# A change to a kernel

A Trainium2 kernel in raw Bass. Each change is traced through the code before it is run; then its result is given, and at the end why.

## The inputs

From the reference program:

~~~python
D_MODEL = 1024
BATCH = 1
SEQ = 512
DEPTH = 1
N_META = 16
ATT_HEADS = 8
ATT_KV_HEADS = 2
ATT_HEAD_DIM = 64
ATT_REP = ATT_HEADS // ATT_KV_HEADS
WINDOW = 128
BLOCK = 128
GLA_HEADS = 4
GLA_DK = 64
GLA_DV = 128
GLA_RANK = 16
GLA_TAU = 16.0
GLA_CHUNK = 64
N_DIR = 2
ATT_WIDTH = ATT_HEADS * ATT_HEAD_DIM
ATT_KV_WIDTH = ATT_KV_HEADS * ATT_HEAD_DIM
GLA_QK_WIDTH = GLA_HEADS * GLA_DK
GLA_WIDTH = GLA_HEADS * GLA_DV
MIX_WIDTH = ATT_WIDTH + GLA_WIDTH
PROJ_WIDTHS = (ATT_WIDTH, ATT_KV_WIDTH, ATT_KV_WIDTH, GLA_QK_WIDTH, GLA_QK_WIDTH, GLA_WIDTH, GLA_WIDTH, N_DIR * GLA_RANK)
IN_WIDTH = sum(PROJ_WIDTHS)
SPLIT_POINTS = tuple(int(v) for v in np.cumsum(PROJ_WIDTHS)[:-1])
D_FF = 2816
LN_EPS = 1e-5
DN_ALPHA = (2.0 * DEPTH) ** 0.25
DN_BETA = (8.0 * DEPTH) ** -0.25
kernel_name = "hymba_swa_gla_macaron_deepnorm_encoder"
_drawn_inputs = setup_inputs
def setup_inputs(seed: int = 0) -> dict:
    key = jax.random.key(seed)
    ks = jax.random.split(key, 24)
    nrm = jax.random.normal
    f32 = jnp.float32
    def gain(k, shape):
        return 1.0 + 0.02 * nrm(k, shape, f32)
    def small(k, shape, s=0.02):
        return s * nrm(k, shape, f32)
    return {
        'x': nrm(ks[0], (BATCH, SEQ, D_MODEL), f32),
        'meta_tokens': nrm(ks[1], (N_META, D_MODEL), f32),
        'ln_in_g': gain(ks[2], (D_MODEL,)),
        'ln_in_b': small(ks[3], (D_MODEL,)),
        'ffn1_ln_g': gain(ks[4], (DEPTH, D_MODEL)),
        'ffn1_ln_b': small(ks[5], (DEPTH, D_MODEL)),
        'ffn1_w_gate': nrm(ks[6], (DEPTH, D_MODEL, D_FF), f32) * D_MODEL ** -0.5,
        'ffn1_w_up': nrm(ks[7], (DEPTH, D_MODEL, D_FF), f32) * D_MODEL ** -0.5,
        'ffn1_w_down': nrm(ks[8], (DEPTH, D_FF, D_MODEL), f32) * (D_FF ** -0.5 * DN_BETA),
        'w_in': nrm(ks[9], (DEPTH, D_MODEL, IN_WIDTH), f32) * D_MODEL ** -0.5,
        'attn_sink': small(ks[10], (DEPTH, ATT_HEADS), 0.5),
        'gla_gate_w2': nrm(ks[11], (DEPTH, N_DIR, GLA_RANK, GLA_QK_WIDTH), f32) * GLA_RANK ** -0.5,
        'gla_gate_b': small(ks[12], (DEPTH, N_DIR, GLA_QK_WIDTH), 0.1),
        'gla_norm_g': gain(ks[13], (DEPTH, GLA_DV)),
        'w_out': nrm(ks[14], (DEPTH, MIX_WIDTH, D_MODEL), f32) * (MIX_WIDTH ** -0.5 * DN_BETA),
        'mix_ln_g': gain(ks[15], (DEPTH, D_MODEL)),
        'mix_ln_b': small(ks[16], (DEPTH, D_MODEL)),
        'ffn2_w_gate': nrm(ks[17], (DEPTH, D_MODEL, D_FF), f32) * D_MODEL ** -0.5,
        'ffn2_w_up': nrm(ks[18], (DEPTH, D_MODEL, D_FF), f32) * D_MODEL ** -0.5,
        'ffn2_w_down': nrm(ks[19], (DEPTH, D_FF, D_MODEL), f32) * (D_FF ** -0.5 * DN_BETA),
        'ffn2_ln_g': gain(ks[20], (DEPTH, D_MODEL)),
        'ffn2_ln_b': small(ks[21], (DEPTH, D_MODEL)),
    }
def setup_inputs(seed=0):
    import zlib
    import numpy as np
    out = dict(_drawn_inputs(seed))
    spreads = {}
    factors = {'attn_sink': 25.626,
     'gla_gate_b': 6.229,
     'gla_norm_g': 23.912,
     'mix_ln_g': 2.828,
     'mix_ln_b': 2.817,
     'ffn2_ln_g': 8.71,
     'ffn2_ln_b': 8.111}
    for name, (base, spread) in spreads.items():
        noise = np.random.default_rng([zlib.crc32(name.encode()), seed]).standard_normal(out[name].shape)
        drawn = base * np.exp(spread * noise) if base else spread * noise
        out[name] = __import__('jax').numpy.asarray(drawn.astype(out[name].dtype))
    for name, factor in factors.items():
        out[name] = (out[name] * factor).astype(out[name].dtype)
    return out
~~~

## The kernel

This version passes the check below. Parts that the changes do not touch are left out, as marked.

~~~python
import itertools
from contextlib import ExitStack
import numpy as np
import concourse.bass as bass
from concourse import mybir
F32 = mybir.dt.float32
F16 = mybir.dt.float16
I32 = mybir.dt.int32
ALU = mybir.AluOpType
ACT = mybir.ActivationFunctionType
AX = mybir.AxisListType
LARGEST = bass.bass_isa.ReduceOp.max
P = 128
D_MODEL, SEQ, N_META = 1024, 512, 16
T = SEQ + N_META
HALF = T // 2
KD = D_MODEL // P
D_FF = 2816
KF = D_FF // P
HEADS, GROUPS, DH = 8, 2, 64
REP = HEADS // GROUPS
WINDOW = BLOCK = 128
NB = SEQ // BLOCK
G_HEADS, DK, DV, RANK, TAU = 4, 64, 128, 16, 16.0
N_DIR = 2
PAIRS = G_HEADS * DK // P
CH = 88
NCH = T // CH
MID = CH // 2
EPS = 1e-5
ALPHA = 2.0 ** 0.25
NEG = -1e30
EXP_LIMIT = 40.0 * TAU
SINK_COL = N_META
# ... lines 35 to 39 left out
C_NORM = 64
C_GATE = 65
C_SINK = 69
N_PAR = C_SINK + HEADS
N_GU, N_DN = KF, KD
IN_COLS = [N_DIR * RANK + 2 * P] + [2 * P] * 8
N_IN, N_OUT = len(IN_COLS), KD // 2
GU = [0, N_GU + N_DN + N_IN + N_OUT]
DN = [GU[0] + N_GU, GU[1] + N_GU]
IN0 = DN[0] + N_DN
OUT0 = IN0 + N_IN
GU_COLS = 2 * KD * P
DN_COLS = KF * P
OUT_COLS = KD * 2 * P
SLOT = DN_COLS
N_CONST = 6
PRODUCTS = ((0, 0), (1, 0), (0, 1))
# ... lines 57 to 61 left out
HID, HID_B, MIX = [0, 3], [1, 4], 2
N_FOUND = 5
# ... lines 64 to 68 left out
NORM_STEPS = 6
# ... lines 70 to 72 left out
def build(nc, xT, params, rel_in, head_in, ident_in, masks_in, reset_in, w2_in,
          gate, up, down, w_in, w_out, out):
    with ExitStack() as ctx:
        def sb(name, shape, dt=F32):
            return ctx.enter_context(nc.sbuf_tensor(name, shape, dt))
        def sem(name):
            return ctx.enter_context(nc.semaphore(name))
        PS = ctx.enter_context(nc.psum_tensor("PS", [P, 8, 512], F32))
        H = sb("H", [P, KD, T])
        X = sb("X", [P, KD, T])
        xs = sb("xs", [P, 2, KD, T], F16)
        stage = sb("stage", [P, 2, SLOT])
        wsp = sb("wsp", [P, 2, 2, SLOT], F16)
        big = sb("big", [P, (KF + 2) * T])
# ... lines 87 to 109 left out
        hm = sb("hm", [P, N_FOUND])
        hall = sb("hall", [P, N_FOUND])
        hexp = sb("hexp", [P, N_FOUND], I32)
# ... lines 113 to 119 stand in the diff
        par = sb("par", [P, N_PAR])
        ident = sb("ident", [P, P])
# ... lines 122 to 130 left out
        arena = sb("arena", [P, 9616])
        pools = {"big": [big, 0, (KF + 2) * T], "arena": [arena, 0, 9616],
                 "X": [X[:, :, :].rearrange("p k t -> p (k t)"), 0, KD * T]}
        def part(pool, shape):
            buf, start, size = pools[pool]
            n = int(np.prod(shape[1:]))
            pools[pool][1] += n
            assert start + n <= size, (pool, start, n, size)
            ap = buf[0:shape[0], start:start + n]
            if len(shape) == 2:
                return ap
            names = "abcd"[:len(shape) - 1]
# ... lines 143 to 150 stand in the diff
        mark = pools["arena"][1]
        gqT = part("X", [P, PAIRS, T])
        gkT = part("X", [P, PAIRS, T])
        V = part("X", [P, PAIRS, N_DIR, T])
# ... lines 155 to 161 left out
        zT = part("big", [N_DIR * RANK, T])
        pools["big"][1] = mark_big
        state = [part(pool, [P, N_DIR, NCH, DV]) for pool in ("arena", "big")]
        a_dir = part("arena", [CH, 2, N_DIR * 2 * CH])
# ... lines 166 to 175 stand in the diff
        scores = tmp_a[:, :, :].rearrange("p a t -> p (a t)")[:, 0:2 * 402]
        scores2 = tmp_b[:, :, :].rearrange("p a t -> p (a t)")[:, 0:2 * 402]
        N_UNIT = NB * REP
        smin = sb("smin", [P, 2 * N_UNIT])
        ssum = sb("ssum", [P, 2 * N_UNIT])
        srec = sb("srec", [P, 2 * N_UNIT])
        def score_buf(n):
            return (scores, scores2)[n // 2 % 2].rearrange("p (a t) -> p a t", a=2)[:, n % 2, :]
# ... lines 184 to 187 left out
        ready0 = sem("ready0")
# ... lines 189 to 203 left out
        w_hi = sem("w_hi")
        w_ready = sem("w_ready")
# ... lines 206 to 212 left out
        h_step = sem("h_step")
        xf_done = sem("xf_done")
        hs_hi = sem("hs_hi")
# ... lines 216 to 224 stand in the diff
        res_a = sem("res_a")
        res_half = sem("res_half")
        res_done = sem("res_done")
        proj_ready = sem("proj_ready")
        proj_done = sem("proj_done")
# ... lines 230 to 254 left out
        o_done = sem("o_done")
        o_sq = sem("o_sq")
        o_ssum = sem("o_ssum")
        o_std = sem("o_std")
        o_rstd = sem("o_rstd")
        o_gated = sem("o_gated")
        o_final = sem("o_final")
# ... lines 262 to 264 left out
        q_scale = sem("q_scale")
        s_ready = sem("s_ready")
# ... lines 267 to 277 stand in the diff
        def pair(bank, rows=P):
            return PS[0:rows, bank:bank + 2, 0:HALF]
        def acc(late, bank):
            return PS[:, bank, 0:SEQ] if late else pair(bank)
        def tokens(late, ap):
            return ap[:, N_META:T] if late else halves(ap)
        def acc_half(late, bank, h):
            return PS[:, bank, h * SEQ // 2:(h + 1) * SEQ // 2] if late else PS[:, bank + h, 0:HALF]
        def w_view(slot, part, kt, cols):
            return wsp[:, slot, part, 0:kt * cols].rearrange("p (k n) -> p k n", k=kt)
        Z = N_DIR * RANK
        TILES = ([("z", 0, 0, 0)] + [("gk", i, 0, Z + P * i) for i in range(PAIRS)] + [("gq", i, 1, P * i) for i in range(PAIRS)]
                 + [("gv", i, 2 + i // NCH, 0) for i in range(2 * NCH)] + [("g", i, 4 + i // 2, P * (i % 2)) for i in range(G_HEADS)]
                 + [("aq", i, 6 + i // 2, P * (i % 2)) for i in range(REP)] + [("ak", 0, 8, 0), ("av", 0, 8, P)])
        GK, GQ, GV, GG, AQ, AK, AV = 1, 3, 5, 5 + 2 * NCH, 9 + 2 * NCH, 13 + 2 * NCH, 14 + 2 * NCH
        LAST_OF = [max(n for n, t in enumerate(TILES) if t[2] == c) for c in range(N_IN)]
        GATES = [(j, d) for j in range(PAIRS) for d in range(N_DIR)]
        UNITS = [(n, j) for n in range(NB) for j in range(REP)]
        def unit_keys(n):
            blocks = [b for b in (n - 1, n, n + 1) if 0 <= b < NB]
            lo, hi = SINK_COL + 1 + BLOCK * blocks[0], SINK_COL + 1 + BLOCK * (blocks[-1] + 1)
# ... lines 299 to 304 left out
        def unit_cols(u):
            return sum(hi - lo for lo, hi in unit_keys(UNITS[u][0])[0])
# ... lines 307 to 364 left out
        def _(pe):
            def sum_tiles(L):
                pe.wait_ge(x_summed, sums_before(L) + N_SUM)
                for h in range(2):
                    nc.tensor.matmul(PS[:, ln_bank(L, 0, h), 0:ln_width(L)], ones[:, :], x_sum[:, token_half(L, h)], start=True, stop=False)
# ... lines 370 to 459 left out
            def proj_start(n):
                pe.wait_ge(w_ready, IN0 + TILES[n][2] + 1)
                pe.wait_ge(proj_done, n + 1)
            def proj_products(n, dst, cols, lhs_is_x, ks=range(KD)):
                _, _, c, col = TILES[n]
                for k in ks:
                    for wp, xp in PRODUCTS:
                        w = w_view((IN0 + c) % 2, wp, KD, IN_COLS[c])[:, k, col:col + cols[0]]
                        x = xs[:, xp, k, cols[1]:cols[2]]
                        mm = nc.tensor.matmul(dst, x if lhs_is_x else w, w if lhs_is_x else x,
                                              start=k == 0 and wp + xp == 0, stop=k == KD - 1 and xp == 1)
                return mm
            def proj_tile(n):
# ... lines 473 to 475 left out
                if kind == "gv":
                    mm = proj_products(n, PS[0:CH, bank, 0:2 * P], (2 * P, CH * (i % NCH), CH * (i % NCH + 1)), True)
                else:
                    for h in range(2):
                        mm = proj_products(n, PS[:, bank + h, 0:HALF], (P, h * HALF, (h + 1) * HALF), False)
                mm.then_inc(proj_ready, 1)
# ... lines 482 to 487 stand in the diff
                    pe.wait_ge(proj_done, n + 2)
                    for t in range(2 * part, 2 * part + 2):
                        lo = N_META + BLOCK * t
                        mm = proj_products(n, PS[:, 0, P * t:P * (t + 1)], (P, lo, lo + BLOCK), True)
                    if part:
                        mm = proj_products(n, PS[0:N_META, 1, 0:P], (P, 0, N_META), True)
                else:
                    if part == 0:
                        proj_start(n)
                    mm = proj_products(n, PS[:, n % 2, 0:SEQ], (P, N_META, T), False, range(4 * part, 4 * part + 4))
                if part:
                    mm.then_inc(proj_ready, 1)
            def gates(q):
                j, d = GATES[q]
                if q == 0:
                    pe.wait_ge(const_loaded, 16 * N_CONST)
                    pe.wait_ge(proj_done, 2 + 1)
# ... lines 505 to 508 left out
                for h in range(2):
                    mm = nc.tensor.matmul(PS[:, bank + h, 0:HALF], w2[:, d, j * P:(j + 1) * P],
# ... lines 511 to 541 left out
            def a_scores(j, c):
# ... lines 543 to 549 left out
                for d in range(N_DIR):
                    for a in range(2):
                        rows = slice(DK * a, DK * (a + 1))
                        mm = nc.tensor.matmul(PS[0:CH, 2 + a, d * CH:(d + 1) * CH],
# ... lines 554 to 556 left out
            def outputs(j, c):
                n = j * NCH + c
                pe.wait_ge(a_done, n + 1)
                if n:
                    pe.wait_ge(o_done, n)
# ... lines 562 to 566 left out
                for a in range(2):
                    rows = slice(DK * a, DK * (a + 1))
                    dst = PS[:, 4 + a, 0:CH]
                    dirs = [d for d in range(N_DIR) if (c > 0 if d == 0 else c < NCH - 1)]
                    nc.tensor.matmul(dst, gv[:, c, (2 * j + a) * DV:(2 * j + a + 1) * DV],
                                     a_sum[:, n % 2, a * CH:(a + 1) * CH], start=True, stop=False)
                    for d in dirs:
                        step = c if d == 0 else NCH - 1 - c
# ... lines 575 to 580 stand in the diff
                    a_scores(j, c + 1)
            def mixer_projections():
# ... lines 583 to 622 left out
                gla_step(0, 5)
                proj_half(AQ, 1)
                gla_states(1, 1)
# ... lines 626 to 652 stand in the diff
                if h < 2:
                    pe.wait_ge(st_done, 2 * PAIRS * (NCH - 1))
                else:
                    pe.wait_ge(o_std, h - 1)
                mm = nc.tensor.matmul(PS[:, 6 + a, 0:SEQ], ones_dv[:, :], o_squares[j][:, a, N_META:T], start=True, stop=True)
                mm.then_inc(o_ssum, 1)
            def att_scores(u):
                n, j = UNITS[u]
                runs, _ = unit_keys(n)
                if u < 2:
                    pe.wait_ge(a_masked, PAIRS * NCH)
                    pe.wait_ge(proj_done, 2 + len(TILES))
                else:
                    pe.wait_ge(s_max, 2 * (u - 1))
                for g in range(GROUPS):
                    rows = slice(DH * g, DH * (g + 1))
                    q = qT[rows, j, N_META + BLOCK * n:N_META + BLOCK * (n + 1)]
                    dst = PS[:, 2 * (u % 2) + g, :]
                    col = 0
                    for lo, hi in runs:
                        mm = nc.tensor.matmul(dst[:, col:col + hi - lo], q, kT[rows, lo:hi], start=True, stop=True)
                        col += hi - lo
                mm.then_inc(s_ready, 1)
# ... lines 676 to 712 stand in the diff
            mixer_projections()
            att_scores(0)
            att_scores(1)
            for u in range(len(UNITS)):
# ... lines 717 to 729 stand in the diff
        @block.scalar
        def _(act):
            act.dma_start(par[:, :], params).then_inc(par_loaded, 16)
            def square(L, h, k):
# ... lines 734 to 737 left out
                nc.scalar.activation(squares[:, n % 4, 0:ln_width(L)], X[:, k, token_half(L, h)], ACT.Square).then_inc(squared, 1)
# ... lines 739 to 745 stand in the diff
                    if h == 0 and chunk_0 is not None:
                        split_hi(*chunk_0)
# ... lines 748 to 764 left out
            def split_hi(c, slot, cols):
                act.wait_ge(w_scale, 4 * c + 3)
                nc.scalar.activation(wsp[:, slot, 0, 0:cols], stage[:, slot, 0:cols], ACT.Copy,
                                     scale=wscale[:, slot:slot + 1]).then_inc(w_hi, 1)
# ... lines 769 to 869 left out
            def keys_out(j, cc):
# ... lines 871 to 874 left out
                nc.scalar.activation(kxT[:, 2 * cc:2 * cc + 2, :],
                                     PS[0:CH, 6 + n % 2, :].rearrange("p (s n) -> p s n", s=2), ACT.Copy).then_inc(kx_done, 1)
            def outputs_out(j, c):
                n = j * NCH + c
                act.wait_ge(o_ready, n + 1)
                nc.scalar.activation(chunk(gO[:, 2 * j:2 * j + 2, :], c), PS[:, 4:6, 0:CH], ACT.Copy).then_inc(o_done, 1)
            def projection_hi(i):
                split_hi(IN0 + i, (IN0 + i) % 2, KD * 2 * P)
            def mixer_projections():
                proj_out(0)
                proj_out(GK)
                proj_out(GK + 1)
                gates_abs(0)
                gates_abs(1)
                projection_hi(2)
# ... lines 890 to 901 stand in the diff
                proj_out(GV + NCH + 1)
                gates_abs(3)
                gates_ln(1)
                proj_out(GV + NCH + 2)
# ... lines 906 to 921 left out
                outputs_out(0, 2)
                keys_out(1, 1)
                outputs_out(0, 3)
# ... lines 925 to 954 stand in the diff
                    nc.scalar.activation(o_squares[j][:, a, N_META:T], gO[:, 2 * j + a, N_META:T], ACT.Square).then_inc(o_sq, 1)
            def norm_root(h):
                j, a = divmod(h, 2)
                act.wait_ge(o_ssum, h + 1)
                nc.scalar.activation(o_rms[j][:, a, N_META:T], PS[:, 6 + a, 0:SEQ], ACT.Sqrt,
                                     bias=eps[:, 0:1]).then_inc(o_std, 1)
            def att_exp(u):
                cols = unit_cols(u)
                for g in range(GROUPS):
                    i = 2 * u + g
                    act.wait_ge(s_max, i + 1)
                    p = score_buf(i)[:, 0:cols]
                    nc.scalar.activation(p, p, ACT.Exp, scale=-1.0, bias=smin[:, i:i + 1],
                                         accum_out=ssum[:, i:i + 1]).then_inc(p_exp, 1)
            def att_copy(u):
                n, j = UNITS[u]
# ... lines 971 to 982 stand in the diff
            act.dma_start(reset[:, :], reset_in).then_inc(const_loaded, 16)
# ... lines 984 to 991 left out
            for u in range(len(UNITS)):
# ... lines 993 to 1001 stand in the diff
                    act.wait_ge(res_ready, KD + 2 * n)
                split_hi(c, c % 2, OUT_COLS if n < N_OUT - 1 else GU_COLS)
# ... lines 1004 to 1007 left out
        def _(dve):
            def add_tile(L, n):
                dve.wait_ge(res_done, 2 + KD * (L - 1) + n + 1)
# ... lines 1011 to 1013 left out
                nc.vector.tensor_tensor(x_sum[:, t], X[:, 0, t] if n == 1 else x_sum[:, t], X[:, n, t], ALU.add).then_inc(x_summed, 1)
# ... lines 1015 to 1109 left out
            def back_scale(i, share):
                one = slice(i, i + 1)
                dve.wait_ge(h_all, i + 1)
                scale_of(hall[:, one], hexp[:, one], hneg[:, one], hscale[:, one], hinv[:, one], h_step, 4 * i)
                dve.wait_ge(h_step, 4 * i + 4)
                nc.vector.tensor_scalar(xinv[:, XF_FOUND + i:XF_FOUND + i + 1], hinv[:, one], share, None, ALU.mult).then_inc(xf_done, 1)
# ... lines 1116 to 1259 left out
            def mask_scores(j, c):
                n = j * NCH + c
                dve.wait_ge(a_ready, n + 1)
                both = a_dir[:, n % 2, :]
                nc.vector.tensor_tensor(both.rearrange("p (a d t) -> p a d t", d=2, a=2),
                                        PS[0:CH, 2:4, 0:2 * CH].rearrange("p a (d t) -> p a d t", d=2),
                                        masks[:, :, :].unsqueeze(1).to_broadcast([CH, 2, N_DIR, CH]),
                                        ALU.mult).then_inc(a_masked, 1)
                dve.wait_ge(a_masked, n + 1)
                if n >= 2:
                    dve.wait_ge(o_ready, n - 1)
                both = both.rearrange("p (a d t) -> p a d t", d=2, a=2)
                nc.vector.tensor_tensor(a_sum[:, n % 2, :].rearrange("p (a t) -> p a t", a=2), both[:, :, 0, :], both[:, :, 1, :],
                                        ALU.add).then_inc(a_done, 1)
            def projection_max(i):
                chunk_max(IN0 + i, (IN0 + i) % 2, (IN0 + i) // 2, KD * 2 * P)
            def projection_scale(i):
                c = IN0 + i
                if i == N_IN:
                    chunk_scale(c, c % 2)
                    return
                chunk_scale(c, c % 2, XF_INQ if i in (1, 6, 7) else XF_IN, 2 + LAST_OF[i - 2] + 1)
                for n, t in enumerate(TILES):
                    if t[0] == "aq" and t[2] == i:
                        dve.wait_ge(out_scale, c + 1)
                        nc.vector.tensor_tensor(qscale[:, t[1]:t[1] + 1], oscale[:, c % 2:c % 2 + 1], head[:, t[1]:t[1] + 1],
                                                ALU.mult).then_inc(q_scale, 1)
            def projection_lo(i):
                chunk_lo(IN0 + i, (IN0 + i) % 2, KD * 2 * P)
            def mixer_projections():
                projection_lo(1)
                sink_columns()
                projection_max(2)
                gate_floor(0)
# ... lines 1294 to 1307 stand in the diff
                decayed_inner(0, 1)
                gate_floor(2)
                projection_scale(4)
# ... lines 1311 to 1333 left out
                projection_lo(6)
                mask_scores(0, 4)
                decayed_inner(1, 1)
                mask_scores(0, 5)
# ... lines 1338 to 1369 stand in the diff
                if step == 0:
                    dve.wait_ge(o_sq, h + 1)
                    nc.vector.tensor_tensor(o, o, sg[:, h, N_META:T], ALU.mult).then_inc(o_gated, 1)
                elif step < 5:
                    dve.wait_ge(o_std, h + 1)
                    q = rms[:, (step - 1) * (SEQ // 4):step * (SEQ // 4)]
                    nc.vector.reciprocal(q, q).then_inc(o_rstd, 1)
                else:
# ... lines 1378 to 1387 stand in the diff
                dve.wait_ge(s_ready, u + 1)
                if u >= 2:
                    dve.wait_ge(pt_ready, 2 * (u - 1))
                for g in range(GROUPS):
# ... lines 1392 to 1398 left out
                    nc.vector.tensor_copy(rels[g][:, start + SINK_COL:start + SINK_COL + 1], sinks[:, h:h + 1]).then_inc(sink_set, 1)
                    dve.wait_ge(sink_set, 2 * u + g + 1)
# ... lines 1401 to 1424 stand in the diff
                                        apply_absolute_value=True).then_inc(b_max, 1)
                dve.wait_ge(b_all, 1)
                gain_bias = ball[:, :].rearrange("p (l v) -> p l v", v=2)
                nc.vector.scalar_tensor_tensor(bound[:, :], gain_bias[:, :, 0], D_MODEL ** 0.5, gain_bias[:, :, 1],
                                               ALU.mult, ALU.add).then_inc(b_step, 1)
# ... lines 1430 to 1432 left out
                nc.vector.tensor_scalar(xinv[:, XF_INQ:XF_INQ + 1], xinv[:, XF_IN:XF_IN + 1], DH ** -0.5, None,
                                        ALU.mult).then_inc(b_step, 1)
                for L in range(3):
                    nc.vector.tensor_scalar(par_s[:, 16 * L:16 * L + 16], par[:, 16 * L:16 * L + 16], xscale[:, L:L + 1], None,
                                            ALU.mult).then_inc(b_step, 1)
# ... lines 1438 to 1454 left out
            chunk_max(IN0 + 1, (IN0 + 1) % 2, (IN0 + 1) // 2, KD * 2 * P)
            layer_norm(1, (IN0 + 1, (IN0 + 1) % 2, XF_INQ))
            mixer_projections()
            dve.wait_ge(o_done, PAIRS * NCH)
# ... lines 1459 to 1484 stand in the diff
                out_scale_of(c, c % 2, XF_FOUND + MIX)
                last = n == N_OUT - 1
                cols = GU_COLS if last else OUT_COLS
# ... lines 1488 to 1500 left out
        def _(pool):
            nc.gpsimd.memset(ones[:, :], 1.0 / D_MODEL).then_inc(ready0, 1)
            nc.gpsimd.memset(ones_dv[:, :], 1.0 / DV).then_inc(ready0, 1)
# ... lines 1504 to 1509 stand in the diff
                pool.wait_ge(w_max, c + 1)
                nc.gpsimd.partition_all_reduce(call[:, c % 2:c % 2 + 1], cmax[:, c % 2:c % 2 + 1], P, LARGEST).then_inc(w_all, 1)
# ... lines 1512 to 1518 stand in the diff
            for f in range(2):
                for c in range(0 if f == 0 else OUT0 + 1, DN[f] + 2):
                    over_all(c)
                    if c == GU[f] + KF_A + 1:
                        over_all_h(HID[f], (KF + 2) * f + KF_A + 1)
                over_all_h(HID_B[f], (KF + 2) * (f + 1))
# ... lines 1525 to 1531 stand in the diff
    band = np.where(dist <= WINDOW, -dist, NEG).astype(np.float32)
    zeros = np.zeros((BLOCK, N_META + 1), np.float32)
    rel = np.concatenate([zeros, band, zeros, band[:, BLOCK:]], 1)
# ... lines 1535 to 1553 left out
    tokens = np.concatenate([meta_tokens, x[0]], 0)
    arrays = {"xT": kcols(tokens.T).reshape(P, KD, 2, HALF).transpose(2, 0, 1, 3).reshape(2, P, -1)}
    cols = [v.reshape(KD, P).T for v in (ln_in_g, ln_in_b, ffn1_ln_g, ffn1_ln_b, mix_ln_g, mix_ln_b, ffn2_ln_g, ffn2_ln_b)]
# ... lines 1557 to 1570 left out
    aq, ak, av, gq, gk, gv, gg, gz = [w_in[0][:, a:b] for a, b in zip(at[:-1], at[1:])]
# ... lines 1572 to 1595 left out
~~~

## The check

Each version is built for the chip and then run in the instruction-level simulator with its race detector on. The run must end, and the outputs must be finite and agree with the reference within bounds. A version can fail by a data race, a semaphore race, a deadlock, NaN or inf, wrong values, a read of memory that it has not written, or a refusal by the build. The simulator fills memory that was never written with NaN and refuses most reads of bytes that still belong to an earlier tile. The race detector takes semaphore waits and drains, with what follows from them, as order. Queue order serves between TensorE's matmuls and transposes, except in the row-tile case below; on another engine it does not order a compute instruction's write after an earlier compute instruction's read, whatever the distance. It also counts as data races, when nothing orders them, two engines on one PSUM bank and 32-partition quadrant, reads included; two matmuls from different row tiles of one tiling mode into one bank and quadrant; and two Pool instructions in which different Q7 cores both read or both write the same 16 partitions, the cores being counted from each operand's start partition. A wait on an engine's compute instruction covers its earlier compute instructions. Most reads of SBUF or PSUM bytes last written under another tensor's name are refused, padding included.

## Change 1, to the kernel above

~~~diff
--- before.py
+++ after.py
@@ -113,7 +113,8 @@
         hneg = sb("hneg", [P, N_FOUND], I32)
         hscale = sb("hscale", [P, N_FOUND])
         hinv = sb("hinv", [P, N_FOUND])
-        mmax = sb("mmax", [P, 1 + NB * REP])
+        mmax = sb("mmax", [P, G_HEADS + 2])
+        mbound = sb("mbound", [P, 4])
         ones = sb("ones", [P, P])
         ones_dv = sb("ones_dv", [P, P])
         eps = sb("eps", [P, 2])
@@ -143,8 +144,9 @@
             return ap.rearrange(f"p ({' '.join(names)}) -> p {' '.join(names)}",
                                 **{n: s for n, s in zip(names, shape[1:])})
         mix = part("big", [P, KD, T])
+        sg = part("big", [P, G_HEADS, T])
+        mark_gv = pools["big"][1]
         gv = part("big", [CH, NCH, G_HEADS * DV])
-        sg = part("big", [P, G_HEADS, T])
         kT = sb("kT", [P, KEYS])
         qT = part("arena", [P, REP, T])
         av = part("arena", [P, NB + 1, P])
@@ -166,10 +168,10 @@
         a_sum = part("arena", [CH, 2, 2 * CH])
         pools["arena"][1] = mark
         pools["X"][1] = 0
-        PT = part("X", [P, GROUPS, 4, REP * BLOCK])
+        pools["big"][1] = mark_gv
+        PT = [part(pool, [P, GROUPS, 4, REP * BLOCK]) for pool in ("X", "big")]
         rel_1 = part("arena", [P, S_MID + S_END])
         rels = (rel, rel_1)
-        diag = part("arena", [P, 2, GROUPS, P])
         gO = mix[:, REP:KD, :]
         pools["X"][1] = 0
         o_squares, o_rms = [[part(pool, [P, 2, T]) for pool in ("X", "arena")] for _ in range(2)]
@@ -216,9 +218,12 @@
         hs_ready = sem("hs_ready")
         x_hi = sem("x_hi")
         x_ready = sem("x_ready")
+        m_part = sem("m_part")
         m_max = sem("m_max")
-        m_hi = sem("m_hi")
         m_ready = sem("m_ready")
+        att_hi = sem("att_hi")
+        o_hi = sem("o_hi")
+        o_lo = sem("o_lo")
         hid_done = sem("hid_done")
         res_ready = sem("res_ready")
         res_ready_b = sem("res_ready_b")
@@ -267,11 +272,10 @@
         s_max = sem("s_max")
         p_exp = sem("p_exp")
         p_rec = sem("p_rec")
-        diag_done = sem("diag_done")
+        p_norm = sem("p_norm")
         pt_ready = sem("pt_ready")
         pt_out = sem("pt_out")
         att_ready = sem("att_ready")
-        att_done = sem("att_done")
         out_done = sem("out_done")
         def halves(ap):
             return ap.rearrange("p (h c) -> p h c", h=2)
@@ -482,6 +486,7 @@
             def proj_half(n, part):
                 kind = TILES[n][0]
                 if kind == "ak":
+                    pe.wait_ge(w_ready, IN0 + N_IN)
                     pe.wait_ge(proj_done, n + 1 + part)
                     mm = proj_products(n, PS[:, 1 - part, 0:HALF], (P, part * HALF, (part + 1) * HALF), False)
                 elif kind == "av":
@@ -575,6 +580,8 @@
                         mm = nc.tensor.matmul(dst, state[j][rows, d, step, :], chunk(q_ex[j][rows, d, :], c),
                                               start=False, stop=d == dirs[-1])
                 mm.then_inc(o_ready, 1)
+            def proj_quarter(n, part):
+                return proj_products(n, PS[:, n % 2, 0:SEQ], (P, N_META, T), False, range(2 * part, 2 * part + 2))
             def gla_step(j, c):
                 outputs(j, c)
                 if c + 1 < NCH:
@@ -626,27 +633,33 @@
                 a_scores(1, 0)
                 proj_half(AQ + 1, 0)
                 gla_states(1, 2)
-                proj_half(AQ + 1, 1)
+                proj_quarter(AQ + 1, 2)
                 gla_states(1, 3)
-                proj_half(AQ + 2, 0)
+                proj_quarter(AQ + 1, 3).then_inc(proj_ready, 1)
                 gla_states(1, 4)
-                proj_half(AQ + 2, 1)
+                proj_start(AQ + 2)
+                proj_quarter(AQ + 2, 0)
                 gla_step(1, 0)
-                proj_half(AQ + 3, 0)
+                proj_quarter(AQ + 2, 1)
+                gla_step(1, 1)
+                proj_quarter(AQ + 2, 2)
+                gla_step(1, 2)
+                proj_quarter(AQ + 2, 3).then_inc(proj_ready, 1)
                 norm_sums(0)
-                gla_step(1, 1)
+                gla_step(1, 3)
+                proj_start(AQ + 3)
+                proj_quarter(AQ + 3, 0)
+                gla_step(1, 4)
+                proj_quarter(AQ + 3, 1)
+                norm_sums(1)
+                gla_step(1, 5)
                 proj_half(AQ + 3, 1)
-                norm_sums(1)
-                gla_step(1, 2)
                 proj_half(AK, 0)
-                gla_step(1, 3)
+                norm_sums(2)
                 proj_half(AK, 1)
-                gla_step(1, 4)
+                norm_sums(3)
                 proj_half(AV, 0)
-                gla_step(1, 5)
                 proj_half(AV, 1)
-                norm_sums(2)
-                norm_sums(3)
             def norm_sums(h):
                 j, a = divmod(h, 2)
                 pe.wait_ge(o_sq, h + 1)
@@ -676,37 +689,59 @@
             def att_transposes(u):
                 n, j = UNITS[u]
                 _, blocks = unit_keys(n)
-                if u == 0:
-                    pe.wait_ge(o_done, PAIRS * NCH)
-                else:
-                    pe.wait_ge(pt_out, 2 * u)
                 for g in range(GROUPS):
-                    pe.wait_ge(diag_done, 2 * u + g + 1)
-                    p = score_buf(2 * u + g)
-                    for i, lo in enumerate([0] + [SINK_COL + 1 + BLOCK * b for b in range(len(blocks))]):
-                        mm = nc.tensor.matmul(PS[:, 4 + g, i * P:(i + 1) * P], p[:, lo:lo + P], diag[:, u % 2, g, :],
-                                              start=True, stop=True)
+                    i = 2 * u + g
+                    if i < 2:
+                        pe.wait_ge(o_done, PAIRS * NCH)
+                    elif i == 2:
+                        pe.wait_ge(o_std, G_HEADS)
+                    else:
+                        pe.wait_ge(pt_out, i - 2)
+                    pe.wait_ge(p_norm, i + 1)
+                    p = score_buf(i)
+                    for b, lo in enumerate([0] + [SINK_COL + 1 + BLOCK * b for b in range(len(blocks))]):
+                        mm = nc.tensor.transpose(PS[:, 4 + i % 3, b * P:(b + 1) * P], p[:, lo:lo + P], ident[:, :])
                     mm.then_inc(pt_ready, 1)
-            def att_values(n):
+            def att_values(n, part):
                 _, blocks = unit_keys(n)
-                u = REP * (n + 1) - 1
-                pe.wait_ge(pt_out, 2 * u + 2)
-                if n >= 2:
-                    pe.wait_ge(att_done, n - 1)
-                else:
-                    pe.wait_ge(o_std, G_HEADS)
+                keys = [0] + [1 + b for b in blocks]
                 cols = REP * BLOCK
-                for g in range(GROUPS):
-                    dst = PS[DH * g:DH * (g + 1), 6 + n % 2, 0:cols]
-                    c = slice(DH * g, DH * (g + 1))
-                    nc.tensor.matmul(dst, av[0:N_META, 0, c], PT[0:N_META, g, 0, 0:cols], start=True, stop=False)
-                    for i, b in enumerate(blocks):
-                        mm = nc.tensor.matmul(dst, av[:, 1 + b, c], PT[:, g, i + 1, 0:cols],
-                                              start=False, stop=i == len(blocks) - 1)
-                mm.then_inc(att_ready, 1)
+                if part == 0:
+                    pe.wait_ge(pt_out, 2 * REP * (n + 1))
+                    if n:
+                        pe.wait_ge(m_ready, n)
+                    else:
+                        pe.wait_ge(o_std, G_HEADS)
+                for i in range(2) if part == 0 else range(2, len(keys)):
+                    rows = BLOCK if keys[i] else N_META
+                    for g in range(GROUPS):
+                        mm = nc.tensor.matmul(PS[DH * g:DH * (g + 1), 7, 0:cols], av[0:rows, keys[i], DH * g:DH * (g + 1)],
+                                              PT[n % 2][0:rows, g, i, 0:cols], start=i == 0, stop=i == len(keys) - 1)
+                if part:
+                    mm.then_inc(att_ready, 1)
+            def out_part(n, gla):
+                c = OUT0 + n // 2
+                if gla:
+                    pe.wait_ge(w_ready, c + 1)
+                    pe.wait_ge(res_done, KD + n + 1)
+                    if n < 2:
+                        pe.wait_ge(s_max, 2 * len(UNITS))
+                if n == KD - 1 and not gla:
+                    sum_tiles(2)
+                for k in range(REP, KD) if gla else range(REP):
+                    if n == 0 and gla:
+                        pe.wait_ge(o_lo, k - REP + 1)
+                    elif n == 0 and k == 0:
+                        pe.wait_ge(m_ready, NB)
+                    for wp, xp in PRODUCTS:
+                        w = w_view(c % 2, wp, KD, 2 * P)[:, k, P * (n % 2):P * (n % 2 + 1)]
+                        mm = nc.tensor.matmul(acc(1, 2 * (n % 2)), w, tokens(1, xs[:, xp, k, :]),
+                                              start=gla and k == REP and wp + xp == 0, stop=not gla and k == REP - 1 and xp == 1)
+                if not gla:
+                    mm.then_inc(res_ready, 1)
             for s in (hid_done, res_done, proj_done):
                 pe.wait_ge(s, 2)
-            pe.wait_ge(ready0, 5)
+            pe.wait_ge(ready0, 6)
             layer_norm(0)
             ffn(0)
             layer_norm(1)
@@ -717,13 +752,18 @@
                 att_transposes(u)
                 if u + 2 < len(UNITS):
                     att_scores(u + 2)
-                if UNITS[u][1] == REP - 1:
-                    att_values(UNITS[u][0])
-            for n in range(KD):
-                c = OUT0 + n // 2
-                pe.wait_ge(w_ready, c + 1)
-                res_tile(1, KD + n, n % 2, lambda p, k: w_view(c % 2, p, KD, 2 * P)[:, k, P * (n % 2):P * (n % 2 + 1)],
-                         lambda p, k: xs[:, p, k, :], KD, m_ready if n == 0 else None, norm=2 if n == KD - 1 else None)
+                n, j = UNITS[u]
+                if n and j < 2:
+                    att_values(n - 1, j)
+            out_part(0, True)
+            att_values(NB - 1, 0)
+            att_values(NB - 1, 1)
+            out_part(1, True)
+            out_part(0, False)
+            out_part(1, False)
+            for n in range(2, KD):
+                out_part(n, True)
+                out_part(n, False)
             layer_norm(2)
             ffn(1)
             layer_norm(3)
@@ -739,7 +779,7 @@
             def layer_norm(L, chunk=None, chunk_0=None):
                 if L == 0:
                     act.wait_ge(par_loaded, 16)
-                    act.wait_ge(ready0, 5)
+                    act.wait_ge(ready0, 6)
                 for h in range(2):
                     for k in range(KD):
                         square(L, h, k)
@@ -890,12 +930,13 @@
                 gates_ln(0)
                 proj_out(GQ)
                 proj_out(GQ + 1)
+                projection_hi(3)
+                proj_out(GV)
                 decays(0, 0)
-                proj_out(GV)
-                projection_hi(3)
                 proj_out(GV + 1)
+                proj_out(GV + 2)
                 decays(0, 1)
-                for n in range(GV + 2, GV + NCH + 1):
+                for n in range(GV + 3, GV + NCH + 1):
                     proj_out(n)
                 gates_abs(2)
                 projection_hi(4)
@@ -925,30 +966,30 @@
                 proj_out(GG + 3)
                 keys_out(1, 2)
                 outputs_out(0, 4)
+                outputs_out(0, 5)
                 projection_hi(7)
-                outputs_out(0, 5)
                 proj_out(AQ)
                 act.wait_ge(dec_dve, 2 * N_DIR * PAIRS)
                 act.wait_ge(dec_ex, 2 * N_DIR * PAIRS)
                 norm_squares(0)
                 proj_out(AQ + 1)
                 projection_hi(8)
+                outputs_out(1, 0)
+                outputs_out(1, 1)
+                outputs_out(1, 2)
                 proj_out(AQ + 2)
-                outputs_out(1, 0)
+                outputs_out(1, 3)
                 norm_root(0)
-                outputs_out(1, 1)
-                proj_out(AQ + 3)
-                norm_root(1)
-                outputs_out(1, 2)
-                split_hi(OUT0, OUT0 % 2, OUT_COLS)
-                outputs_out(1, 3)
-                proj_out(AK)
                 outputs_out(1, 4)
                 outputs_out(1, 5)
+                norm_root(1)
                 norm_squares(1)
+                proj_out(AQ + 3)
+                split_hi(OUT0, OUT0 % 2, OUT_COLS)
+                norm_root(2)
+                proj_out(AK)
+                norm_root(3)
                 proj_out(AV)
-                norm_root(2)
-                norm_root(3)
             def norm_squares(j):
                 act.wait_ge(o_done, NCH * (j + 1))
                 for a in range(2):
@@ -971,12 +1012,24 @@
                 k = len(unit_keys(n)[1]) + 1
                 if n == 0:
                     act.wait_ge(o_final, 2)
-                else:
-                    act.wait_ge(att_ready, n)
+                elif n >= 2:
+                    act.wait_ge(att_ready, n - 1)
                 for g in range(GROUPS):
                     act.wait_ge(pt_ready, 2 * u + g + 1)
-                    nc.scalar.activation(PT[:, g, 0:k, j * P:(j + 1) * P],
-                                         PS[:, 4 + g, 0:k * P].rearrange("p (k n) -> p k n", n=P), ACT.Copy).then_inc(pt_out, 1)
+                    nc.scalar.activation(PT[n % 2][:, g, 0:k, j * P:(j + 1) * P],
+                                         PS[:, 4 + (2 * u + g) % 3, 0:k * P].rearrange("p (k n) -> p k n", n=P), ACT.Copy).then_inc(pt_out, 1)
+            def block_cols(n):
+                return slice(N_META + n * BLOCK, N_META + (n + 1) * BLOCK)
+            def att_out_hi(n):
+                act.wait_ge(att_ready, n + 1)
+                act.wait_ge(h_step, 4 * MIX + 3)
+                nc.scalar.activation(xs[:, 0, 0:REP, block_cols(n)], PS[:, 7, :].rearrange("p (r m) -> p r m", r=REP), ACT.Copy,
+                                     scale=hscale[:, MIX:MIX + 1]).then_inc(att_hi, 1)
+            def gla_out_hi(h):
+                act.wait_ge(o_final, h + 1)
+                act.wait_ge(h_step, 4 * MIX + 3)
+                nc.scalar.activation(xs[:, 0, REP + h, N_META:T], gO[:, h, N_META:T], ACT.Copy,
+                                     scale=hscale[:, MIX:MIX + 1]).then_inc(o_hi, 1)
             layer_norm(0, (GU[0] + 1, 1, GU_COLS), (0, 0, GU_COLS))
             act.dma_start(ident[:, :], ident_in).then_inc(const_loaded, 16)
             act.dma_start(masks[:, :, :], masks_in).then_inc(const_loaded, 16)
@@ -993,9 +1046,12 @@
                 att_copy(u)
                 if u + 2 < len(UNITS):
                     att_exp(u + 2)
-            for k in range(KD):
-                act.wait_ge(h_step, 4 * MIX + 3)
-                nc.scalar.activation(xs[:, 0, k, N_META:T], mix[:, k, N_META:T], ACT.Copy, scale=hscale[:, MIX:MIX + 1]).then_inc(m_hi, 1)
+                n, j = UNITS[u]
+                if n and j == 2:
+                    att_out_hi(n - 1)
+                if n == NB - 1:
+                    gla_out_hi(j)
+            att_out_hi(NB - 1)
             for n in range(N_OUT):
                 c = OUT0 + n + 1
                 if n:
@@ -1294,14 +1350,14 @@
                 gate_floor(1)
                 projection_scale(2)
                 projection_lo(2)
+                projection_max(3)
                 gates(0)
+                projection_scale(3)
                 gates(1)
                 exponents(0, 0)
                 exponents(0, 1)
-                projection_max(3)
+                projection_lo(3)
                 decayed_outer(0, 0)
-                projection_scale(3)
-                projection_lo(3)
                 decayed_outer(0, 1)
                 decayed_inner(0, 0)
                 projection_max(4)
@@ -1338,32 +1394,55 @@
                 projection_max(7)
                 state_step(1, 0)
                 projection_scale(7)
-                norm_step(0)
                 state_step(1, 1)
                 mask_scores(1, 0)
                 projection_lo(7)
                 state_step(1, 2)
-                norm_step(NORM_STEPS)
+                norm_step(0)
                 state_step(1, 3)
                 projection_max(8)
                 state_step(1, 4)
+                norm_step(NORM_STEPS)
                 projection_scale(8)
+                for c in range(1, NCH):
+                    mask_scores(1, c)
                 projection_lo(8)
-                mask_scores(1, 1)
-                norm_step(1)
-                norm_step(2)
-                mask_scores(1, 2)
-                norm_step(3)
-                norm_step(4)
-                mask_scores(1, 3)
-                norm_step(5)
+                for n in range(1, NORM_STEPS):
+                    norm_step(n)
                 projection_max(N_IN)
-                mask_scores(1, 4)
+                norm_step(NORM_STEPS + 1)
+                norm_step(NORM_STEPS + 2)
                 projection_scale(N_IN)
+                norm_step(NORM_STEPS + 3)
+                norm_step(NORM_STEPS + 4)
                 projection_lo(N_IN)
-                mask_scores(1, 5)
-                for n in range(NORM_STEPS + 1, 2 * NORM_STEPS):
+                norm_step(2 * NORM_STEPS - 1)
+                gate_bound()
+                for n in range(2 * NORM_STEPS, 3 * NORM_STEPS):
                     norm_step(n)
+                value_bound()
+            def gate_bound():
+                dve.wait_ge(proj_done, 2 + GG + G_HEADS)
+                for h in range(G_HEADS):
+                    nc.vector.tensor_reduce(mmax[:, h:h + 1], sg[:, h, N_META:T], AX.X, ALU.max,
+                                            apply_absolute_value=True).then_inc(m_part, 1)
+                nc.vector.tensor_reduce(mbound[:, 0:1], par[:, C_NORM:C_NORM + 1], AX.X, ALU.max,
+                                        apply_absolute_value=True).then_inc(m_part, 1)
+                dve.wait_ge(m_part, G_HEADS + 1)
+                nc.vector.tensor_reduce(mbound[:, 1:2], mmax[:, 0:G_HEADS], AX.X, ALU.max).then_inc(m_part, 1)
+                dve.wait_ge(m_part, G_HEADS + 2)
+                nc.vector.scalar_tensor_tensor(mbound[:, 2:3], mbound[:, 0:1], DV ** 0.5, mbound[:, 1:2],
+                                               ALU.mult, ALU.mult).then_inc(m_part, 1)
+            def value_bound():
+                dve.wait_ge(proj_done, 2 + len(TILES))
+                nc.vector.tensor_reduce(mmax[:, G_HEADS:G_HEADS + 1], av[:, 1:NB + 1, :], AX.XY, ALU.max,
+                                        apply_absolute_value=True).then_inc(m_part, 1)
+                nc.vector.tensor_reduce(mmax[0:N_META, G_HEADS + 1:G_HEADS + 2], av[0:N_META, 0, :], AX.X, ALU.max,
+                                        apply_absolute_value=True).then_inc(m_part, 1)
+                dve.wait_ge(m_part, G_HEADS + 5)
+                nc.vector.tensor_reduce(mbound[:, 3:4], mmax[:, G_HEADS:G_HEADS + 2], AX.X, ALU.max).then_inc(m_part, 1)
+                dve.wait_ge(m_part, G_HEADS + 6)
+                nc.vector.tensor_tensor(hm[:, MIX:MIX + 1], mbound[:, 2:3], mbound[:, 3:4], ALU.max).then_inc(m_max, 1)
             def norm_step(n):
                 h, step = divmod(n, NORM_STEPS)
                 o, rms = gO[:, h, N_META:T], o_rms[h // 2][:, h % 2, N_META:T]
@@ -1378,10 +1457,6 @@
                     dve.wait_ge(o_rstd, 4 * (h + 1))
                     dve.wait_ge(o_gated, h + 1)
                     nc.vector.scalar_tensor_tensor(o, o, par[:, C_NORM:C_NORM + 1], rms, ALU.mult, ALU.mult).then_inc(o_final, 1)
-            def largest_gla():
-                dve.wait_ge(o_final, G_HEADS)
-                nc.vector.tensor_reduce(mmax[:, 0:1], gO[:, :, N_META:T], AX.XY, ALU.max,
-                                        apply_absolute_value=True).then_inc(m_max, 1)
             def att_max(u):
                 n, j = UNITS[u]
                 cols = unit_cols(u)
@@ -1401,24 +1476,25 @@
                     nc.vector.tensor_tensor_reduce(out=score_buf(i)[:, 0:cols], in0=PS[:, 2 * (u % 2) + g, 0:cols], in1=bias, scale=-slope,
                                                    scalar=-NEG, op0=ALU.add, op1=ALU.min,
                                                    accum_out=smin[:, i:i + 1]).then_inc(s_max, 1)
-            def att_recip(u):
+            def att_norm(u):
                 for g in range(GROUPS):
                     i = 2 * u + g
                     dve.wait_ge(p_exp, i + 1)
                     nc.vector.reciprocal(srec[:, i:i + 1], ssum[:, i:i + 1]).then_inc(p_rec, 1)
-                if u >= 2:
-                    dve.wait_ge(pt_ready, 2 * (u - 1))
                 for g in range(GROUPS):
                     i = 2 * u + g
+                    p = score_buf(i)[:, 0:unit_cols(u)]
                     dve.wait_ge(p_rec, i + 1)
-                    nc.vector.tensor_scalar(diag[:, u % 2, g, :], ident[:, :], srec[:, i:i + 1], None, ALU.mult).then_inc(diag_done, 1)
-            def att_out(n):
-                dve.wait_ge(att_ready, n + 1)
-                dst = mix[:, 0:REP, N_META + n * BLOCK:N_META + (n + 1) * BLOCK]
-                nc.vector.tensor_copy(dst, PS[:, 6 + n % 2, :].rearrange("p (r m) -> p r m", r=REP)).then_inc(att_done, 1)
-                dve.wait_ge(att_done, n + 1)
-                nc.vector.tensor_reduce(mmax[:, 1 + n * REP:1 + (n + 1) * REP], dst, AX.X, ALU.max,
-                                        apply_absolute_value=True).then_inc(m_max, 1)
+                    nc.vector.tensor_scalar(p, p, srec[:, i:i + 1], None, ALU.mult).then_inc(p_norm, 1)
+            def att_out_lo(n):
+                t = slice(N_META + n * BLOCK, N_META + (n + 1) * BLOCK)
+                dve.wait_ge(att_hi, n + 1)
+                nc.vector.scalar_tensor_tensor(xs[:, 1, 0:REP, t], PS[:, 7, :].rearrange("p (r m) -> p r m", r=REP),
+                                               hscale[:, MIX:MIX + 1], xs[:, 0, 0:REP, t], ALU.mult, ALU.subtract).then_inc(m_ready, 1)
+            def gla_out_lo(h):
+                dve.wait_ge(o_hi, h + 1)
+                nc.vector.scalar_tensor_tensor(xs[:, 1, REP + h, N_META:T], gO[:, h, N_META:T], hscale[:, MIX:MIX + 1],
+                                               xs[:, 0, REP + h, N_META:T], ALU.mult, ALU.subtract).then_inc(o_lo, 1)
             def layer_norm_scales():
                 dve.wait_ge(par_loaded, 16)
                 nc.vector.tensor_reduce(bmax[:, :], par[:, 0:48].rearrange("p (v k) -> p v k", k=KD), AX.X, ALU.max,
@@ -1459,26 +1535,22 @@
             nc.vector.tensor_copy(rel_1[:, :], rel[:, :]).then_inc(rel_copied, 1)
             att_max(0)
             att_max(1)
-            att_recip(0)
+            att_norm(0)
             for u in range(len(UNITS)):
                 if u + 1 < len(UNITS):
-                    att_recip(u + 1)
+                    att_norm(u + 1)
                 if u + 2 < len(UNITS):
                     att_max(u + 2)
-                if UNITS[u][1] == REP - 1:
-                    att_out(UNITS[u][0])
-                if u < 2 * NORM_STEPS:
-                    norm_step(2 * NORM_STEPS + u)
-                elif u == 2 * NORM_STEPS:
-                    largest_gla()
-            dve.wait_ge(m_max, NB + 1)
-            nc.vector.tensor_reduce(hm[:, MIX:MIX + 1], mmax[:, :], AX.X, ALU.max).then_inc(m_max, 1)
-            back_scale(MIX, 1.0 / ALPHA)
-            for k in range(KD):
-                dve.wait_ge(m_hi, k + 1)
-                t = slice(N_META, T)
-                nc.vector.scalar_tensor_tensor(xs[:, 1, k, t], mix[:, k, t], hscale[:, MIX:MIX + 1], xs[:, 0, k, t],
-                                               ALU.mult, ALU.subtract).then_inc(m_ready, 1)
+                n, j = UNITS[u]
+                if u == 1:
+                    back_scale(MIX, 1.0 / ALPHA)
+                if u < NORM_STEPS:
+                    norm_step(3 * NORM_STEPS + u)
+                if n and j == 2:
+                    att_out_lo(n - 1)
+                if n == NB - 1:
+                    gla_out_lo(j)
+            att_out_lo(NB - 1)
             dve.wait_ge(xf_done, MIX + 1)
             for n in range(N_OUT):
                 c = OUT0 + n
@@ -1504,6 +1576,7 @@
             nc.gpsimd.memset(eps[:, 0:1], EPS).then_inc(ready0, 1)
             nc.gpsimd.memset(eps[:, 1:2], EPS / ALPHA ** 2).then_inc(ready0, 1)
             nc.gpsimd.memset(kT[:, SINK_COL:SINK_COL + 1], 0.0).then_inc(ready0, 1)
+            nc.gpsimd.memset(mmax[:, G_HEADS + 1:G_HEADS + 2], 0.0).then_inc(ready0, 1)
             for n, s in enumerate((hid_done, hid_done, res_done, res_done, proj_done, proj_done)):
                 nc.gpsimd.memset(credit[:, n:n + 1], 0.0).then_inc(s, 1)
             def over_all(c):
@@ -1512,7 +1585,7 @@
             def over_all_h(i, after):
                 pool.wait_ge(h_max if i != MIX else m_max, after)
                 nc.gpsimd.partition_all_reduce(hall[:, i:i + 1], hm[:, i:i + 1], P, LARGEST).then_inc(h_all, 1)
-            pool.wait_ge(ready0, 5)
+            pool.wait_ge(ready0, 6)
             nc.gpsimd.partition_all_reduce(warm[:, 0:1], ones[:, 0:1], P, LARGEST).then_inc(warmed, 1)
             pool.wait_ge(b_max, 1)
             nc.gpsimd.partition_all_reduce(ball[:, :], bmax[:, :], P, LARGEST).then_inc(b_all, 1)
@@ -1525,7 +1598,7 @@
                 for c in range(DN[f] + 2, OUT0 + 1 if f == 0 else DN[f] + N_DN):
                     over_all(c)
                 if f == 0:
-                    over_all_h(MIX, NB + 2)
+                    over_all_h(MIX, 1)
 def shape_constants():
     i, m = np.arange(BLOCK)[:, None], np.arange(3 * BLOCK)[None, :]
     dist = np.abs(m - BLOCK - i).astype(np.float32)
~~~

### Trace

1. The hunks, in order.
- `mmax` is resized to 6 columns, and `mbound` (4 columns) is new.
- `sg` moves before `gv` in `big`, with `mark_gv` between them.
- `PT` becomes two buffers, one in X and one in `big` at `mark_gv`. `diag` goes, so the arena parts after `rel_1` move down.
- Semaphores: `m_part`, `att_hi`, `o_hi`, `o_lo` and `p_norm` arrive; `m_hi`, `diag_done` and `att_done` go.
- PE: a `w_ready` wait for "ak", `proj_quarter`, a new mixer order, transposes on banks 4 to 6, values on bank 7 in two parts, and `out_part`.
- ACT: a new mixer order, `att_copy` on three banks, `att_out_hi`, `gla_out_hi`.
- DVE: chunk 3 is earlier, masks and norm steps are reordered, and `gate_bound`, `value_bound`, `att_norm`, `att_out_lo` and `gla_out_lo` are new.
- Pool: a sixth `ready0` memset, and MIX waits for `m_max` 1.

2. Storage. `mix` takes 4224 floats and `sg` 2112, so `mark_gv` = 6336. `gv` ends at 9408. `PT[1]` takes 2·4·512 = 4096 and ends at 10432 of 12672. `PT[0]` takes 4096 of X's 4224. Can `PT[1]` overwrite live `gv` or the `big` state? Its first writer is `att_copy(4)`, behind `pt_ready`. The transposes sit behind every `outputs` call on PE and behind `o_done` 12, so the readers of `gv` and `state` are finished. The contents at lines 155 to 161 are left out. `sg`, still read by `norm_step`, lies below 6336.

3. Arena shift. `o_squares[1]` and `o_rms[1]` now start 512 floats lower, directly after `rel_1`. `norm_squares(1)` waits `o_done` 12, which follows PE's last read of the old contents. `rel_1` is written after the same count, and the three do not overlap.

4. Bound arithmetic. `m_part` rises by 4+1 to 5, and the wait is G_HEADS+1 = 5. The next reduce makes 6 (wait 6), and the product makes 7. The value reduces make 8 and 9 (wait 9), then 10 (wait 10). `m_max` becomes 1, which Pool awaits. Who writes `mmax[16:128, 5]`? The Pool memset, before Pool's `ready0` 6 wait and the `b_all` increment that DVE has awaited; DVE writes rows 0:16 later. That read is initialised and ordered.

5. Is the bound valid? The normalised value is at most sqrt(128) per element, times |g| and |sg| on the same partition. Attention is a weighted mean of `av` whose weights sum to at most 1, so it is bounded by max |v|; Pool then reduces over partitions. A loose bound costs some of the range of the low fp16 part, not correctness on this scale.

6. `proj_quarter`. AQ+1 gets k 0..3 from `proj_half`, then 4..5 and 6..7. AQ+2 gets four quarters after `proj_start`. AQ+3 gets 0..1, 2..3, then `proj_half(...,1)` with 4..7. Each increments `proj_ready` once. AK (n=25) part 0 uses bank 1 at `proj_done` 26, so tile 23 is out; part 1 uses bank 0 at 27, so tile 24 is out. `w_ready` IN0+9 is chunk 8.

7. Mixer deadlock? DVE `projection_scale(8)` needs `proj_done` 25, tile AQ+1. PE finishes that before `gla_states(1, 4)`, and ACT takes it before `projection_hi(8)`. `mask_scores(1, 5)` (n=11) needs `o_ready` 10, that is `outputs(1, 3)`. That call needs `o_done` 9 from `outputs_out(1, 2)`, and PE's preceding `norm_sums(0)` needs only `o_sq` 1 and `st_done` 20, which `state_step(1, 4)` supplies earlier. `outputs(1, 5)` needs `o_done` 11; ACT's earlier `norm_root(0)` has its sums. `proj_half(AK, 0)` needs `projection_lo(8)`, queued after the masks, which need nothing from AK. `projection_scale(N_IN)` follows steps needing `o_std` 2, and `norm_root(1)` precedes `split_hi(OUT0)`. No cycle.

8. Chunk 3. Its scale waits for `proj_done` 7, tile GQ+1. ACT reaches that after `gates_ln(0)`, while DVE has passed both `gate_floor` calls. Whether `gates_ln(0)` needs more is left out; `gates(0)`, its consumer, precedes on DVE. `projection_hi(3)` follows `proj_out(GQ + 1)`, so the slot is free.

9. Transposes. Index i=0,1,2 goes to banks 4,5,6. The first two wait `o_done` 12, and i=2 waits `o_std` 4, the last reads of 6 and 7. For i=3, `pt_out` 1 frees bank 4; for i=31, `pt_out` 29 covers copy 28, the same bank. Input, identity and output are fp32. The Trainium skill's PSUM page says transposes write the input dtype uncast, so the types agree. `att_norm` writes the score buffer before `p_norm`; `att_max(u+2)` rewrites it after `pt_ready` 2(u+1). Closed.

10. Values. Can the split accumulation be broken? At u=4, part 0 waits `pt_out` 8; part 1 comes at u=5. Nothing else uses bank 7 between them. Groups g=0 and 1 occupy partitions 0-63 and 64-127, and by the PSUM page `first_mm` clears only the quadrants written. Edge blocks have three keys: indices 0,1 then 2, with stop on 2. Middle blocks have four. Part 0 for n=1 waits `m_ready` 1, after ACT's read and then DVE's read chained by `att_hi`.

11. PT reuse and attention deadlock. `att_copy(8)` (n=2) waits `att_ready` 1, and u=12 waits 2, given at PE u=9. At u=6 ACT waits `att_ready` 1 from PE u=5. `att_exp(8)` before it needs `att_max(8)`, which DVE issues before `att_out_lo(0)`; that max needs `att_scores(8)` and `pt_ready` 14, both issued by PE at u=6. PE at u=8 needs `m_ready` 1 from DVE u=6. At u=14 both engines serve block 2 before head 2. `back_scale` at u=1 needs `h_all` 3, and Pool's last earlier chunk, OUT0, had its max in the mixer.

12. `out_part`. For n=0 the first half starts bank 0 after `s_max` 32, and `o_lo` 1..4 gate k=4..7. After `att_values(3, ·)`, n=1 starts bank 2. The second halves wait `m_ready` 4 and stop at k=3, product (0,1). n=2 waits `res_done` 11, i.e. 2+8+1, so tile 0 is drained. `res_ready` rises once per tile, matching ACT's `KD + 2 * n`. The body of the replaced `res_tile`, including any half-tile signalling on the last tile, is left out.

13. Overwriting `xs`. ACT's first write is behind `att_ready` 1, past PE's last projection. `gla_out_hi(h)` waits `o_final` h+1; DVE subtracts after `o_hi`. PE reads after `o_lo`.

14. Forecast. No printed line leads to a failure. The riskiest new access is the bank 7 accumulation with two readers, closed by `pe.wait_ge(m_ready, n)`. The remaining doubt is the unseen `res_tile` and gate lines. The version should pass.

Verdict before the run: it passes the check (chance of passing: 80 in 100).

### Result

The version passed the check. It also gave the right result on a Trainium2 chip.

## Why change 1 passed

A near version failed with a data race:

~~~text
RaceCondition: Single-core race (core 0)
READ(wsp) without proper synchronization with prior op WRITE(wsp) which is DVE instruction #559, but this READ is only synchronized with DVE instructions through #558.
Prior Instruction I-5962 : DVE TensorScalarPtr wait:S[w_hi]>=39 out=[dt.float16@wsp_set+2816:[[11264, 128], [1, 2048]]] in=[dt.float32@stage_set:[[5632, 128], [1, 2048]], dt.float32@wscale_set:[[2, 128], [1, 1]], dt.float16@wsp_set:[[11264, 128], [1, 2048]]] op0=AluOpType.mult reverse0=False op1=AluOpType.subtract reverse1=False apply_transpose=False is_tensor_scalar_addr=False is_scalar_tensor_tensor=True is_tensor_tensor_scan=False negate_second_output=False  update:S[w_ready]++1
[cut]
~~~

From that version to this one:

~~~diff
--- before.py
+++ after.py
@@ -487,4 +487,5 @@
                 kind = TILES[n][0]
                 if kind == "ak":
+                    pe.wait_ge(w_ready, IN0 + N_IN)
                     pe.wait_ge(proj_done, n + 1 + part)
                     mm = proj_products(n, PS[:, 1 - part, 0:HALF], (P, part * HALF, (part + 1) * HALF), False)
~~~

The easiest place to break was the first read of input chunk 8 by `proj_half(AK, 0)`. The "ak" branch never calls `proj_start`, so in the near version it had only `proj_done`, which counts ACT's copies.

In the kernel before the change, DVE issued `projection_lo(8)` before `mask_scores(1, 1)`. PE's `pe.wait_ge(a_done, n + 1)` in `outputs(1, 1)` and `outputs(1, 2)` therefore covered the write before `proj_half(AK, 0)`. The change puts masks 1 to 5 ahead of `projection_lo(8)`. The wait in `outputs(1, 5)` then reaches only the last mask add.

The message fits. IN0 = 22 + 8 = 30, so `w_hi` >= 39 is chunk 38, input chunk 8. It is in slot 0, and the write lands at offset 2816 (the low part), 2048 columns wide. DVE #559 is that write, and #558 is likely the add of `mask_scores(1, 5)`. The reader's line is cut, so the AK matmul is the likely reader.

The added `pe.wait_ge(w_ready, IN0 + N_IN)` waits for 39, the increment on #559. It also covers the later AK half and the AV reads. The deciding rule, that a wait on an instruction does not cover later instructions of that engine, comes from the check's text and the message.

The trace in hindsight. The forecast was right. Steps 6 and 7 hold the deciding facts: "`w_ready` IN0+9 is chunk 8" (30 + 9 = 39), and `proj_half(AK, 0)` needs `projection_lo(8)`, now after the masks. Neither asks which wait had ordered that read before, so the moved cover through `a_done` went unseen, and step 14 ranked bank 7 as riskiest instead.

The sizes in step 2 and the counts in steps 4, 9, 11 and 12 recount as written.

Steps 2, 8 and 12 noted left-out lines (155 to 161, `gates_ln(0)`, `res_tile`). The pass settles these doubts for this version, and the given chip result was also right.

To carry over. When work on one engine is reordered, find each consumer whose only order with a producer came from a wait on a later instruction of that engine. Check that a wait on the producer's own semaphore, here `w_ready` for the last input chunk, stands before the first read.
